# A change to a kernel

A Trainium2 kernel in Tile. Each change is traced through the code before it is run; then its result is given, and at the end why.

## The inputs

From the reference program:

~~~python
D_MODEL = 1024
BATCH = 1
SEQ = 256
DEPTH = 1
CHUNK = 64
N_META = 16
EPS = 1e-6
DN_HEADS = 8
DN_HEAD_DIM = 128
DN_QK = DN_HEADS * DN_HEAD_DIM
DN_V = DN_HEADS * DN_HEAD_DIM
CONV_WIDTH = 4
GLA_HEADS = 4
GLA_KEY_DIM = 128
GLA_VAL_DIM = 256
GLA_QK = GLA_HEADS * GLA_KEY_DIM
GLA_V = GLA_HEADS * GLA_VAL_DIM
GLA_RANK = 16
GLA_TAU = 16.0
N_GROUPS = 8
EXPERTS_PER_GROUP = 8
N_EXPERTS = N_GROUPS * EXPERTS_PER_GROUP
TOP_K = 2
D_EXPERT = 512
MOE_BLOCK = 256
IN_SPLITS = (DN_QK, DN_QK, DN_V, DN_V, DN_HEADS, DN_HEADS,
             GLA_QK, GLA_QK, GLA_V, GLA_V, GLA_RANK, D_MODEL, D_MODEL)
D_IN = sum(IN_SPLITS)
kernel_name = 'streaming_hybrid_deltanet_gla_hmoe'
_drawn_inputs = setup_inputs
def setup_inputs(seed: int = 0) -> dict:
    key = jax.random.key(seed)
    ks = jax.random.split(key, 24)
    def nrm(k, shape, scale):
        return jax.random.normal(k, shape, jnp.float32) * scale
    def gain(k, shape):
        return 1.0 + 0.05 * jax.random.normal(k, shape, jnp.float32)
    dt = jnp.exp(jax.random.uniform(ks[5], (DEPTH, DN_HEADS), jnp.float32,
                                    minval=float(np.log(1e-3)), maxval=float(np.log(1e-1))))
    return {
        'x': nrm(ks[0], (BATCH, SEQ, D_MODEL), 1.0),
        'meta_tokens': nrm(ks[1], (N_META, D_MODEL), 1.0),
        'norm_mix': gain(ks[2], (DEPTH, D_MODEL)),
        'w_in': nrm(ks[3], (DEPTH, D_MODEL, D_IN), D_MODEL ** -0.5),
        'conv_dn': nrm(ks[4], (DEPTH, CONV_WIDTH, DN_QK * 2 + DN_V), CONV_WIDTH ** -0.5),
        'a_log': jnp.log(jax.random.uniform(ks[6], (DEPTH, DN_HEADS), jnp.float32, minval=1.0, maxval=16.0)),
        'dt_bias': dt + jnp.log(-jnp.expm1(-dt)),
        'norm_head_dn': gain(ks[7], (DEPTH, DN_HEAD_DIM)),
        'w_proj_dn': nrm(ks[8], (DEPTH, DN_V, D_MODEL), DN_V ** -0.5),
        'w_alpha': nrm(ks[9], (DEPTH, GLA_RANK, GLA_QK), GLA_RANK ** -0.5),
        'b_alpha': nrm(ks[10], (DEPTH, GLA_QK), 0.1),
        'norm_head_gla': gain(ks[11], (DEPTH, GLA_VAL_DIM)),
        'w_proj_gla': nrm(ks[12], (DEPTH, GLA_V, D_MODEL), GLA_V ** -0.5),
        'w_out': nrm(ks[13], (DEPTH, D_MODEL, D_MODEL), D_MODEL ** -0.5),
        'norm_ffn': gain(ks[14], (DEPTH, D_MODEL)),
        'w_group': nrm(ks[15], (DEPTH, D_MODEL, N_GROUPS), D_MODEL ** -0.5),
        'b_group': nrm(ks[16], (DEPTH, N_GROUPS), 0.01),
        'w_router': nrm(ks[17], (DEPTH, D_MODEL, N_EXPERTS), D_MODEL ** -0.5),
        'b_router': nrm(ks[18], (DEPTH, N_EXPERTS), 0.01),
        'w1': nrm(ks[19], (DEPTH, N_EXPERTS, D_MODEL, D_EXPERT), D_MODEL ** -0.5),
        'w3': nrm(ks[20], (DEPTH, N_EXPERTS, D_MODEL, D_EXPERT), D_MODEL ** -0.5),
        'w2': nrm(ks[21], (DEPTH, N_EXPERTS, D_EXPERT, D_MODEL), D_EXPERT ** -0.5),
        'norm_final': gain(ks[22], (D_MODEL,)),
    }
def setup_inputs(seed=0):
    import zlib
    import numpy as np
    out = dict(_drawn_inputs(seed))
    spreads = {}
    factors = {'b_group': 5.026, 'b_router': 13.187, 'norm_head_gla': 2.69}
    for name, (base, spread) in spreads.items():
        noise = np.random.default_rng([zlib.crc32(name.encode()), seed]).standard_normal(out[name].shape)
        drawn = base * np.exp(spread * noise) if base else spread * noise
        out[name] = __import__('jax').numpy.asarray(drawn.astype(out[name].dtype))
    for name, factor in factors.items():
        out[name] = (out[name] * factor).astype(out[name].dtype)
    return out
~~~

## The kernel

This version passes the check below. Parts that the changes do not touch are left out, as marked.

~~~python
import math
from contextlib import ExitStack
import numpy as np
import concourse.bass as bass
import concourse.tile as tile
from concourse import mybir
from concourse.bass import ds
F32 = mybir.dt.float32
F32R = mybir.dt.float32r
BF16 = mybir.dt.bfloat16
I32 = mybir.dt.int32
AF = mybir.ActivationFunctionType
ALU = mybir.AluOpType
AX = mybir.AxisListType
PSUM = bass.MemoryType.PSUM
P = 128
D = 1024
KT = D // P
NX = 256
NM = 16
T = NX + NM
EPS = 1e-6
NEG = -30000.0
NE = 64
CAP = 32
ITEMS = 16
O_Q, O_K, O_V, O_Z, O_A, O_B = 0, 1024, 2048, 3072, 4096, 4104
O_GQ, O_GK, O_GV, O_R, O_LR, O_G1, O_G2 = 4112, 4624, 5136, 6160, 7184, 7200, 8224
def const_array():
# ... lines 30 to 32 left out
    def put(name, a):
        full = np.zeros((P, a.shape[1]), np.float32)
        full[:a.shape[0]] = a
        where[name] = (sum(c.shape[1] for c in cols), a.shape[1])
        cols.append(full)
# ... lines 38 to 58 left out
    cuts.append(sum(c.shape[1] for c in cols))
    put("slots", np.broadcast_to(1.0 + np.arange(P) % CAP, (P, P)))
    put("wt8", np.broadcast_to(8.0 - np.arange(8), (P, 8)))
    put("steps", np.broadcast_to(32.0 * np.arange(1, 8), (P, 7)))
    put("icode", np.broadcast_to((np.arange(64)[:, None] * 8 + np.arange(1, 8)[None, :] + 1).reshape(1, 448), (P, 448)))
    put("ecode", np.broadcast_to(256.0 * np.arange(64), (P, 64)))
    return np.concatenate(cols, 1).astype(np.float32), where, cuts
CONSTS, CW, (CUT1, CUT2) = const_array()
class Stop(Exception):
    pass
def build(tc, a, dbg=None, stop=None):
    nc = tc.nc
    V, S, G, PE = nc.vector, nc.scalar, nc.gpsimd, nc.tensor
    ctx = ExitStack()
    with ctx:
        _body(tc, a, dbg, stop, ctx, nc, V, S, G, PE)
def _body(tc, a, dbg, stop, ctx, nc, V, S, G, PE):
    def tap(name, ap):
        if dbg is not None and name in dbg:
            nc.sync.dma_start(dbg[name], ap)
    def stt(out, in0, scalar, in1, op0, op1, **kw):
        V.scalar_tensor_tensor(out, in0, scalar, in1, op0=op0, op1=op1, **kw)
    def ts(out, in0, s1, s2, op0, op1=None, eng=None, **kw):
        e = eng or V
        if op1 is None:
            e.tensor_scalar(out, in0, s1, None, op0=op0, **kw)
        else:
            e.tensor_scalar(out, in0, s1, s2, op0=op0, op1=op1, **kw)
    def tt(out, in0, in1, op, eng=None):
        (eng or V).tensor_tensor(out, in0, in1, op)
    def act(out, in_, func=AF.Copy, **kw):
        S.activation(out, in_, func, **kw)
    def mm(out, lhsT, rhs, start=True, stop=True, **kw):
        PE.matmul(out, lhsT, rhs, start=start, stop=stop, **kw)
    const = ctx.enter_context(tc.tile_pool(name="const", bufs=1))
    keep = ctx.enter_context(tc.tile_pool(name="keep", bufs=1))
    h = keep.tile([P, 2, D], F32, name="h")
    xv = a["x"].rearrange("b (t p) d -> p (b t) d", p=P)
    nc.sync.dma_start(h[:, 0], xv[:, 0])
    c1 = const.tile([P, CUT1], F32, name="c1")
    S.dma_start(c1, a["consts"][:, 0:CUT1])
    nc.sync.dma_start(h[:, 1], xv[:, 1])
    ctile = [(c1, 0, CUT1)]
    def C(name, rows=P):
        o, n = CW[name]
        for t, lo, hi in ctile:
            if lo <= o < hi:
                return t[:rows, o - lo:o - lo + n]
    ident, ones = C("ident"), C("ones")
    def power(out, x, name):
        n, w = x.shape
        G.tensor_tensor(out, x, C(name, n)[:, :w], ALU.pow)
    w1v = a["w1"][0].rearrange("e (p k) f -> e p k f", p=P)
    w3v = a["w3"][0].rearrange("e (p k) f -> e p k f", p=P)
    w2v = a["w2"][0].rearrange("e (j p) d -> e p j d", p=P)
    ring_free, ring = [], {}
    ring_n = [0]
    def ring_add(pool, n):
        for _ in range(n):
            ring_free.append((pool, f"ring{ring_n[0]}"))
            ring_n[0] += 1
    def ring_half(n):
        e, part, hf = n // 6, n // 2 % 3, n % 2
        if hf == 0:
            slot = ring_free.pop(0)
            ring[e, part] = (slot[0].tile([P, 4096], F32, name=slot[1], bufs=1), slot)
        t = ring[e, part][0]
        if part < 2:
            nc.sync.dma_start(t.rearrange("p (w k f) -> p w k f", w=2, k=4)[:, hf],
                              (w1v, w3v)[hf][e, :, 4 * part:4 * part + 4])
        else:
            nc.sync.dma_start(t.rearrange("p (j d) -> p j d", j=4)[:, 2 * hf:2 * hf + 2],
                              w2v[e, :, 2 * hf:2 * hf + 2])
    nload = [0]
    def ring_more(n=6 * NE):
        while n and nload[0] < 6 * NE and (nload[0] % 2 or ring_free):
            ring_half(nload[0])
            nload[0] += 1
            n -= 1
    def ring_take(e, part):
        t, slot = ring.pop((e, part))
        ring_free.append(slot)
        return t
    mx = ExitStack()
    acts = mx.enter_context(tc.tile_pool(name="acts", bufs=1))
    cm = acts.tile([P, CUT2 - CUT1], F32, name="cm")
    ctile.append((cm, CUT1, CUT2))
    small = acts.tile([P, 3 + 96 + 16], F32, name="small")
    convw = small[:, 3:99]
    tri = C("tri")
    wp = mx.enter_context(tc.tile_pool(name="wp", bufs=1))
    phase = ExitStack()
    late = [phase.enter_context(tc.tile_pool(name="dnp", bufs=1))]
    mr = ExitStack()
    xhl = mr.enter_context(tc.tile_pool(name="xhl", bufs=1, side="right"))
    wk = mr.enter_context(tc.tile_pool(name="wk", bufs=2, side="right"))
    pip = mx.enter_context(tc.tile_pool(name="pip", bufs=2, space=PSUM))
    pch = mx.enter_context(tc.tile_pool(name="pch", bufs=6, space=PSUM))
    def ps():
        return pch.tile([P, 512], F32, name="ch")
    def wt(shape, name, bufs=2, dt=F32):
        return wk.tile(shape, dt, name=name, bufs=bufs)
# ... lines 161 to 163 left out
    def lane(n):
        def f(shape, name, bufs=None, dt=F32):
            if name in slot_of:
                return wk.tile(shape, dt, name=f"lane{n}{slot_of[name]}", bufs=1)
            return wk.tile(shape, dt, name=name, bufs=2)
        f.n = n
        return f
    lanes = [lane(0), lane(1)]
    slabs = []
    units = []
    def add_units(src, off, n, mov, names):
        for i in range(n):
            if i % 2 == 0:
                slabs.append((src, off + i * P, min(256, (n - i) * P)))
            units.append(dict(name=names(i), slab=len(slabs) - 1, half=i % 2, mov=mov))
    slab_tile, slab_done = {}, [0]
    def slab_load(s):
        while slab_done[0] <= s and slab_done[0] < len(slabs):
            i = slab_done[0]
            src, off, n = slabs[i]
            t = wp.tile([P, KT, 256], F32, name="slab", bufs=2)
            nc.sync.dma_start(t[:, :, :n], src.rearrange("(k p) c -> p k c", p=P)[:, :, off:off + n])
            slab_tile[i] = t
            slab_done[0] += 1
            if ring_n[0]:
                ring_more(1)
    wsplit = {}
    def split(src_ap, n, key, eng):
        wh = wp.tile([P, KT, P], F32R, name="wh", bufs=3)
        wl = wp.tile([P, KT, P], F32R, name="wl", bufs=3)
        act(wh[:, :, :n], src_ap)
        tt(wl[:, :, :n], src_ap, wh[:, :, :n].bitcast(F32), ALU.subtract, eng=eng)
        wsplit[key] = (wh, wl)
    def prep(u):
        d = units[u]
        if "slab" not in d:
            split(wsp, P, u, V)
            return
        slab_load(d["slab"] + 1)
        t = slab_tile[d["slab"]]
        split(t[:, :, d["half"] * P:d["half"] * P + P], P, u, V)
    xh = xhl.tile([P, KT, T], F32R, name="xh")
    xl = xhl.tile([P, KT, T], F32R, name="xl")
    dnp = late[0]
    jk = dnp.tile([P, 4, 2, T], F32, name="kq", bufs=2).rearrange("p a b c -> p (a b c)")
    xm = dnp.tile([P, 4, 2, T], F32, name="kq", bufs=2).rearrange("p a b c -> p (a b c)")[:NM, :D]
    nc.sync.dma_start(xm, a["meta_tokens"])
    nmb = dnp.tile([P, 4, T], F32, name="vT", bufs=2).rearrange("p a b -> p (a b)")[:, :D]
    S.dma_start(nmb, a["norm_mix"].to_broadcast([P, D]))
# ... lines 213 to 215 left out
    wsp = dnp.tile([P, 4, T], F32, name="vT", bufs=2).rearrange("p a b -> p (a b)")[:, :D].rearrange("p (k c) -> p k c", k=KT)
    G.memset(wsp, 0.0)
    wiv = w_in.rearrange("(k p) c -> p k c", p=P)
    full = slice(0, T)
    xtok = slice(NM, T)
    for hb in range(2):
        o = hb * 4 * P
# ... lines 223 to 243 left out
    dtb = acts.tile([P, 8], F32, name="dtb")
    S.dma_start(dtb, a["dt_bias"].to_broadcast([P, 8]))
    alb = acts.tile([P, 8], F32, name="alb")
    S.dma_start(alb, a["a_log"].to_broadcast([P, 8]))
    wal = acts.tile([P, 512], F32, name="wal")
    S.dma_start(wal[64:80], a["w_alpha"][0])
    S.dma_start(wal[80:81], a["b_alpha"])
    nfp = const.tile([P, KT], F32, name="nfp")
    V.tensor_copy(nfp, small[:, 107:115])
    wr = acts.tile([P, KT, 72], F32, name="wr")
    with nc.allow_non_contiguous_dma(reason="router columns"):
        G.dma_start(wr[:, :, 0:8], a["w_group"][0].rearrange("(k p) c -> p k c", p=P))
        G.dma_start(wr[:, :, 8:72], a["w_router"][0].rearrange("(k p) c -> p k c", p=P))
    for k in range(KT):
        ts(wr[:, k], wr[:, k], small[:, 99 + k:100 + k], None, ALU.mult)
    brt = const.tile([P, 72], F32, name="brt")
    G.dma_start(brt[:, 0:8], a["b_group"].to_broadcast([P, 8]))
    G.dma_start(brt[:, 8:72], a["b_router"].to_broadcast([P, 64]))
    def load_x(src, n, col, which):
        ss, rs = wt([P, 1], "ss"), wt([P, 1], "rs")
        if which == 0:
            act(jk[:n, 0:D], src, AF.Square, accum_out=ss[:n])
        else:
            stt(jk[:n, D:2 * D], src, 1.0, src, ALU.mult, ALU.mult, accum_out=ss[:n])
        ts(rs[:n], ss[:n], 1.0 / D, EPS, ALU.mult, ALU.add)
        power(rs[:n], rs[:n], "mhalf")
        stt(src, src, rs[:n], nmb[:n], ALU.mult, ALU.mult)
        for k0 in range(0, KT, 4):
            p = ps()
            for k in range(4):
                PE.transpose(p[:, k * n:k * n + n], src[:, (k0 + k) * P:(k0 + k + 1) * P], ident[:n, :n])
            v = p[:, :4 * n].rearrange("p (k x) -> p k x", k=4)
            o = slice(k0, k0 + 4), slice(col, col + n)
            act(xh[:, o[0], o[1]], v)
            tt(xl[:, o[0], o[1]], v, xh[:, o[0], o[1]].bitcast(F32), ALU.subtract)
# ... lines 279 to 286 left out
    dn = (acts.tile([P, 8, NX], F32R, name="dnh"), acts.tile([P, 8, NX], F32R, name="dnl"))
    gl, tg = [], []
    Sdn = dnp.tile([P, 8, P], F32, name="Sdn")
    def silu2(out, src_ap, n):
        th = wt([P, T], "th", bufs=2)
        act(th[:, :n], src_ap, AF.Tanh, scale=0.5)
        stt(out, th[:, :n], 1.0, src_ap, ALU.add, ALU.mult)
    def conv_evac(p, out, c, lo):
        n = T - lo
        w = convw[:, 4 * c:4 * c + 4]
        acc = wt([P, T], "acc", bufs=2)
        act(acc[:, :n], p[:, lo:T], AF.Copy, scale=w[:, 3:4])
        for back in (1, 2, 3):
            b = max(0, back - lo)
            stt(acc[:, b:n], p[:, lo + b - back:T - back], w[:, 3 - back:4 - back], acc[:, b:n], ALU.mult, ALU.add)
        silu2(out, acc[:, :n], n)
    def evac(d, p):
        nm = d["name"]
# ... lines 305 to 319 left out
        elif kind == "z":
            z2[nm[1]] = dnp.tile([P, NX], F32, name="z2", bufs=6)
# ... lines 322 to 334 left out
        elif kind in ("g1", "g2"):
            act(tg[kind == "g2"][:, nm[1], :], p[:, :NX], AF.Tanh, scale=0.5)
        elif kind == "y1":
            stt(tg[0][:, nm[1], :], tg[0][:, nm[1], :], 1.0, p[:, :NX], ALU.add, ALU.mult)
# ... lines 339 to 346 left out
    def product(p, w, mv, k0, k1):
        wh, wl = w
        mh, ml = mv
        for k in range(k0, k1):
            mm(p, wh[:, k], mh(k), start=(k == 0), stop=False)
            mm(p, wh[:, k], ml(k), start=False, stop=False)
            mm(p, wl[:, k], mh(k), start=False, stop=(k == KT - 1))
    def moving(d):
        m = d["mov"]
        if m == "dn":
            return (lambda k: dn[0][:, k]), (lambda k: dn[1][:, k]), NX
        if m == "gla":
            return (lambda k: gl[0][:, k]), (lambda k: gl[1][:, k]), NX
        return (lambda k: xh[:, k, m]), (lambda k: xl[:, k, m]), m.stop - m.start
    def dense(u0, u1):
        for u in range(u0, u1):
# ... lines 363 to 366 left out
            if d["name"] == ("y1", 0):
# ... lines 368 to 371 left out
                rtp = ctx.enter_context(tc.tile_pool(name="rtp", bufs=1, side="right", reuse_waits="tile"))
                ring_add(ctx.enter_context(tc.tile_pool(name="ringa", bufs=1, side="right", reuse_waits="tile")), RING1)
# ... lines 374 to 377 left out
            if d["name"][0] in ("k", "v") and d["name"][1] % 4 == 0:
                b = d["name"][1] // 4
                if d["name"][0] == "k":
                    kq[b] = dnp.tile([P, 4, 2, T], F32, name="kq", bufs=2)
                else:
                    vT[b] = dnp.tile([P, 4, T], F32, name="vT", bufs=2)
            mh, ml, n = moving(d)
            p = pip.tile([P, T], F32, name="ip")
# ... lines 386 to 393 left out
    abT = acts.tile([P, T], F32, name="abT")
# ... lines 395 to 398 left out
    ga = acts.tile([P, 3, 8], F32, name="ga")
    be = acts.tile([P, 3, 8], F32, name="be")
    gc = acts.tile([P, 2, 8], F32, name="gc")
    egc = acts.tile([P, 2, 8], F32, name="egc")
    negegc = acts.tile([P, 2, 8], F32, name="negegc")
    ekd = acts.tile([P, 2, 8], F32, name="ekd")
    egl = acts.tile([P, 2, 8], F32, name="egl")
    gmk = acts.tile([P, 3, 2], F32, name="gmk")
    ekm = acts.tile([P, 2], F32, name="ekm")
    la = acts.tile([P, 3, 512], F32, name="la")
    def early(wt):
# ... lines 410 to 414 left out
        for c in range(3):
            q = ps()
            tok, n = (slice(NM + c * P, NM + c * P + P), P) if c < 2 else (slice(0, NM), NM)
            mm(q[:n], lrT[64:81, tok], wal[64:81])
            pl.append((q, n))
# ... lines 420 to 429 left out
        act(az, z, AF.Abs)
        act(az, az, AF.Exp, scale=-1.0)
        act(az, az, AF.Ln, bias=1.0)
        stt(az, z, 0.0, az, ALU.max, ALU.add)
        ea = wt([P, 8], "ea")
        act(ea, alb, AF.Exp)
        stt(ga, az, -1.0, ea[:, None, :].to_broadcast([P, 3, 8]), ALU.mult, ALU.mult)
        act(be, bb, AF.Exp, scale=-1.0)
        ts(be, be, 1.0, None, ALU.add)
        V.reciprocal(be, be)
        for c, (q, n) in enumerate(pl):
            t = wt([P, 512], "lat")
            act(t[:n], q[:n], AF.Abs)
            act(t[:n], t[:n], AF.Exp, scale=-1.0)
            act(t[:n], t[:n], AF.Ln, bias=1.0)
            stt(la[:n, c], q[:n], 0.0, t[:n], ALU.min, ALU.subtract)
# ... lines 446 to 472 left out
    X32 = [acts.tile([P, 4, 32], F32, name=f"X32{i}") for i in range(2)]
    X64 = [acts.tile([P, 4, 64], F32, name=f"X64{i}") for i in range(2)]
    for x in X32 + X64:
        G.memset(x, 0.0)
    def inverse(B, n, top, wt):
        W = n * P
        def fl(t):
            return t.rearrange("p n x -> p (n x)")
        def masked(name):
            t = wt([P, n, P], "Bs")
            tt(t, B, C(name)[:, None, :].to_broadcast([P, n, P]), ALU.mult, eng=G)
            return t
        Vv = wt([P, n, P], "Vv")
        Vt = wt([P, n, P], "Vt")
        b8 = masked("blk8")
        bc, ex = wt([P, n, 8], "bc"), wt([P, n, 8, 8], "ex")
        V.tensor_reduce(bc, b8.rearrange("p n (b i) -> p n i b", i=8), axis=AX.X, op=ALU.add)
        tt(ex, bc[:, :, None, :].to_broadcast([P, n, 8, 8]), mod8[:, None, :, None].to_broadcast([P, n, 8, 8]), ALU.mult)
        yield 2
        p = ps()
        mm(p[:, :n * 64], blk8, ex.rearrange("p n k i -> p (n k i)"))
        pl = p[:, :n * 64].rearrange("p (n k i) -> p n k i", n=n, k=8)
        vc, tm = wt([P, n, 8], "vc"), wt([P, n, 8], "tm")
# ... lines 496 to 508 left out
        for s in (8, 16):
            if s > top:
                break
            last = 2 * s > top
            px = ps()
            for m in range(n):
                mm(px[:, m * P:m * P + P], bs[:, m], Vt[:, m])
            X = wt([P, n, P], "X")
            act(fl(X), px[:, :W])
            if s == 8 and not last:
                bs = masked("lvl16")
            yield 1
            pv = ps()
            for m in range(n):
                mm(pv[:, m * P:m * P + P], X[:, m], Vv[:, m])
            if not last:
                pt = ps()
                for m in range(n):
# ... lines 527 to 531 left out
        if top < 64:
            return
        x3, x6 = X32[wt.n], X64[wt.n]
        px = ps()
# ... lines 536 to 550 left out
        for b in (32, 96):
            act(Vv[b - 32:b, :, b:b + 32], pv[b - 32:b, 0:32 * n].rearrange("p (n x) -> p n x", n=n), AF.Copy, scale=-1.0)
        yield 1
        px = ps()
# ... lines 555 to 564 left out
    def meta(b, wt):
# ... lines 566 to 579 left out
        km = wt([P, P], "mkm")
        act(km, p[:, 0:P], AF.Copy, scale=ekm[:, b:b + 1])
        dd = wt([P, P], "mdd")
        stt(dd, p[:, 3 * P:], gmk[:, 0, b:b + 1], C("negm"), ALU.subtract, ALU.min)
# ... lines 584 to 591 left out
        B = wt([P, 1, P], "mB")
# ... lines 593 to 599 left out
        vt = wt([P, P], "mvt")
        act(vt, p[:, :P], AF.Copy, scale=c)
        yield 1
        for hh in range(4):
# ... lines 604 to 607 left out
    def pair(hp, wt):
        h0 = 2 * hp
        b, i0 = h0 // 4, h0 % 4
        def K(hh, c):
            return kq[b][:, i0 + hh, 0, NM + c * P:NM + c * P + P]
        def Q(hh, c):
            return kq[b][:, i0 + hh, 1, NM + c * P:NM + c * P + P]
        def KQ(hh, c):
            return kq[b][:, i0 + hh, :, NM + c * P:NM + c * P + P]
        def VV(hh, c):
            return vT[b][:, i0 + hh, NM + c * P:NM + c * P + P]
        order = [(hh, c) for hh in range(2) for c in range(2)]
        def col(t, m):
            hh, c = order[m]
            return t[:, c, h0 + hh:h0 + hh + 1]
        def hc(t):
            return t[:, :, h0:h0 + 2].rearrange("p c x -> p x c")
        pk, pv, pq = ps(), ps(), ps()
        for m, (hh, c) in enumerate(order):
            PE.transpose(pk[:, m * P:m * P + P], K(hh, c), ident)
        for m, (hh, c) in enumerate(order):
            PE.transpose(pv[:, m * P:m * P + P], VV(hh, c), ident)
        for m, (hh, c) in enumerate(order):
            PE.transpose(pq[:, m * P:m * P + P], Q(hh, c), ident)
        kt = wt([P, 4, P], "kt")
# ... lines 633 to 654 left out
        pg = ps()
        for m, (hh, c) in enumerate(order):
            mm(pg[:, m * P:m * P + P], ga[:, c, h0 + hh:h0 + hh + 1].to_broadcast([P, P]), tri)
        dec = wt([P, 4, P], "dec")
# ... lines 659 to 667 left out
        B, QK = wt([P, 4, P], "B"), wt([P, 4, P], "QK")
        for m, (hh, c) in enumerate(order):
            stt(B[:, m], pkk[hh][:, c, 0], c4[:, m:m + 1], dec[:, m], ALU.mult, ALU.mult)
        for hh in range(2):
# ... lines 672 to 676 left out
        for c in range(2):
# ... lines 678 to 683 left out
            for hh in range(2):
                m = 2 * hh + c
                stt(r[:, hh], p[:, hh * 256:hh * 256 + P], col(negegc, m), vr[:, m], ALU.mult, ALU.add)
                act(qs[:, hh], p[:, hh * 256 + P:hh * 256 + 256], AF.Copy, scale=col(egc, m))
            yield 1
            p = ps()
# ... lines 690 to 692 left out
            for hh in range(2):
                m = 2 * hh + c
                act(vt[:, hh], p[:, hh * P:hh * P + P], AF.Copy, scale=c4[:, m:m + 1])
                if c == 0:
                    ts(vk[:, hh], p[:, hh * P:hh * P + P], cek[:, m:m + 1], None, ALU.mult)
# ... lines 698 to 708 left out
            yield 1
        sso, sc = wt([P, 4], "sso"), wt([P, 4], "sc")
        for m in range(4):
            act(junk, o[:, m], AF.Square, accum_out=sso[:, m:m + 1])
        tt(sc, rq, rq, ALU.mult)
        tt(sc, sc, sso, ALU.mult)
        ts(sc, sc, 1.0 / P, EPS, ALU.mult, ALU.add)
        power(sc, sc, "mhalf")
        tt(sc, sc, rq, ALU.mult)
        for m in range(4):
            ts(o[:, m], o[:, m], sc[:, m:m + 1], None, ALU.mult)
        yield 2
        p = ps()
# ... lines 722 to 729 left out
    half = acts.tile([P, 3], F32, name="half")
# ... lines 731 to 733 left out
    for i in range(2):
        t = acts.tile([P, 2, P], F32, name=f"attz{i}")
        G.memset(t, 0.0)
        attz.append(t)
    triu = acts.tile([P, P], I32, name="triu")
    V.tensor_copy(triu, tri)
    def gla(hd, wt):
        q, k = gla_in["q", hd], gla_in["k", hd]
        v0, v1 = gla_in["v", hd, 0], gla_in["v", hd, 1]
        fs = slice(hd * P, hd * P + P)
        p = ps()
        for c in range(2):
# ... lines 746 to 751 left out
        for c in range(2):
            for f, v in enumerate((v0, v1)):
                PE.transpose(pv[:, (2 * c + f) * P:(2 * c + f + 1) * P], v[:, NM + c * P:NM + c * P + P], ident)
        act(vt.rearrange("p a b x -> p (a b x)"), pv)
        vm = wt([NM, 2, P], "gvm")
        pm = ps()
        for f, v in enumerate((v0, v1)):
            PE.transpose(pm[:NM, f * P:f * P + P], v[:, 0:NM], ident)
        act(vm.rearrange("p b x -> p (b x)"), pm[:NM, :256])
        bx = bs[:, NM:].rearrange("p (c s) -> p c s", s=64)
        bp = bs[:, NM:].rearrange("p (c s) -> p c s", s=P)
        E = wt([P, 1040], "gE")
# ... lines 764 to 769 left out
        kx = wt([P, NX], "gkx")
        act(kx, E[:, 256:512], AF.Exp, scale=-1.0)
        act(E, E, AF.Exp)
        el = wt([P, 2], "gel")
# ... lines 774 to 805 left out
        po = ps()
        mm(po[:, 0:256], at[:, 0], vt[:, 0], start=True, stop=False)
        mm(po[:, 0:256], E[:, 0:P], S1, start=False, stop=True)
        mm(po[:, 256:512], at[:, 1], vt[:, 1], start=True, stop=False)
        mm(po[:, 256:512], E[:, P:256], S2, start=False, stop=True)
        ss, sc = wt([P, 2], "gss"), wt([P, 2], "gsc")
        junk = wt([P, 256], "gj")
        for c in range(2):
            act(junk, po[:, c * 256:c * 256 + 256], AF.Square, accum_out=ss[:, c:c + 1])
        ts(sc, ss, 1.0 / (P * 256), EPS, ALU.mult, ALU.add)
        power(sc, sc, "mhalf")
        ts(sc, sc, P ** -0.5, None, ALU.mult)
        o = wt([P, 2, 256], "go")
        for c in range(2):
            ts(o[:, c], po[:, c * 256:c * 256 + 256], sc[:, c:c + 1], None, ALU.mult)
        yield 2
        while not gl:
# ... lines 823 to 834 left out
    waiting = [(early, (), {("s", 0)}, ("early",))]
# ... lines 836 to 859 left out
    def late_phase():
        phase.close()
        p = mx.enter_context(tc.tile_pool(name="glp", bufs=1, reuse_waits="tile"))
        gl.extend([p.tile([P, 8, NX], F32R, name="glh"), p.tile([P, 8, NX], F32R, name="gll")])
        tg.extend([p.tile([P, 8, NX], F32, name="tg1"), p.tile([P, 8, NX], F32, name="tg2")])
    def drain(*names):
        while not set(names) <= emitted:
            tick[0] += 1
            step_chains()
# ... lines 869 to 879 left out
    hph = rtp.tile([P, 2, KT, P], F32R, name="hph")
    hpl = rtp.tile([P, 2, KT, P], F32R, name="hpl")
    ssp = rtp.tile([P, 2, 4], F32, name="ssp")
    lgp = [ps(), ps()]
    for s in range(4):
        slab_load(min(s0 + s + 1, s0 + 3))
        p = [pip.tile([P, T], F32, name="ip") for _ in range(2)]
        for kh in range(2):
            wh, wl = wp.tile([P, 4, 256], F32R, name="wh", bufs=3), wp.tile([P, 4, 256], F32R, name="wl", bufs=3)
            src = slab_tile[s0 + s][:, 4 * kh:4 * kh + 4]
            act(wh, src)
            tt(wl, src, wh.bitcast(F32), ALU.subtract)
            for t in range(2):
                o = p[t][:, 0:256]
                for k in range(4):
                    kk = 4 * kh + k
                    th, tl = mg[0][:, kk, t * P:t * P + P], mg[1][:, kk, t * P:t * P + P]
                    mm(o, th, wh[:, k], start=(kk == 0), stop=False)
                    mm(o, th, wl[:, k], start=False, stop=False)
                    mm(o, tl, wh[:, k], start=False, stop=(kk == KT - 1))
        pt = ps()
        for t in range(2):
# ... lines 902 to 905 left out
        hT = rtp.tile([P, 2, NX], F32, name="hT", bufs=2)
        act(hT, pt.rearrange("p (k x) -> p k x", k=2))
        for k in range(2):
            for t in range(2):
                mm(lgp[t][:, 0:72], hT[:, k, t * P:t * P + P], wr[:, 2 * s + k], start=(s == 0 and k == 0), stop=(s == 3 and k == 1))
        for t in range(2):
            hs = h[:, t, s * 256:s * 256 + 256]
            junk = rtp.tile([P, 256], F32, name="junk", bufs=1)
            act(junk, hs, AF.Square, accum_out=ssp[:, t, s:s + 1])
            v = hs.rearrange("p (d k) -> p k d", k=KT)
            o = hph[:, t, :, 32 * s:32 * s + 32]
            act(o, v)
            tt(hpl[:, t, :, 32 * s:32 * s + 32], v, o.bitcast(F32), ALU.subtract)
    rst = const.tile([P, 2], F32, name="rst")
# ... lines 920 to 922 left out
    lg = const.tile([P, 2, 72], F32, name="lg")
# ... lines 924 to 927 left out
    if stop == "mixer":
        return
    mo = ctx.enter_context(tc.tile_pool(name="mo", bufs=1, reuse_waits="tile"))
    w2p = ctx.enter_context(tc.tile_pool(name="w2p", bufs=2, reuse_waits="tile"))
    pm = ctx.enter_context(tc.tile_pool(name="pm", bufs=1, space=PSUM, reuse_waits="tile"))
    c2 = mo.tile([P, CONSTS.shape[1] - CUT2], F32, name="c2")
# ... lines 934 to 936 left out
    def rt(shape, name):
        return mo.tile(shape, F32, name=name)
    def rmax(out, x):
        V.tensor_reduce(out, x, axis=AX.X, op=ALU.max)
    b8 = [P, 2, 8]
    wt8 = C2("wt8")[:, None, :].to_broadcast(b8)
    def first_max(x, name):
        m, q, i = rt([P, 2], name + "m"), rt(b8, name + "q"), rt([P, 2], name + "i")
        rmax(m, x)
        tt(q, x, m[:, :, None].to_broadcast(b8), ALU.is_equal)
        tt(q, q, wt8, ALU.mult)
        rmax(i, q)
        tt(q, q, i[:, :, None].to_broadcast(b8), ALU.is_equal)
        return m, q
    g8 = lg[:, :, 0:8]
    gm, ohg = first_max(g8, "g")
# ... lines 953 to 963 left out
    def spread(out, x):
        tt(out.rearrange("p t (g e) -> p t g e", g=8), ohg[:, :, :, None].to_broadcast(b88),
           x[:, :, None, :].to_broadcast(b88), ALU.mult)
    spread(oh, o12)
    prk = pm.tile([P, 512], F32, name="misc")
    mm(prk[:, 0:64], C("strict"), oh[:, 0])
    mm(prk[:, 64:128], ones, oh[:, 0], start=True, stop=False)
    mm(prk[:, 64:128], C("strict"), oh[:, 1], start=False, stop=True)
    mm(prk[:, 128:192], ones, oh[:, 0], start=True, stop=False)
    mm(prk[:, 128:192], ones, oh[:, 1], start=False, stop=True)
    rp = rt([P, 2, 64], "rp")
    stt(rp, prk[:, 0:128].rearrange("p (t e) -> p t e", t=2), 1.0, oh, ALU.add, ALU.mult)
# ... lines 976 to 997 left out
        tt(eo, eo, ec, ALU.mult)
        V.tensor_reduce(cd, eo, axis=AX.X, op=ALU.add)
    over = rt([P, 64, 7], "over")
    tt(over, cnt[:, :, None].to_broadcast([P, 64, 7]), C2("steps")[:, None, :].to_broadcast([P, 64, 7]), ALU.is_gt)
    nit, niti = rt([P, 1], "nit"), mo.tile([P, 1], I32, name="niti")
    V.tensor_reduce(nit, over.rearrange("p a b -> p (a b)"), axis=AX.X, op=ALU.add)
    V.tensor_copy(niti, nit)
    ov = over.rearrange("p a b -> p (a b)")
    tt(ov, ov, C2("icode"), ALU.mult)
    items, itemi = rt([P, ITEMS], "items"), mo.tile([P, ITEMS], I32, name="itemi")
    V.max(items[:, 0:8], ov)
    V.match_replace(out=ov, in_to_replace=items[:, 0:8], in_values=ov, imm_value=0.0)
    V.max(items[:, 8:16], ov)
    ts(items, items, 1.0, 1.0, ALU.max, ALU.subtract)
    V.tensor_copy(itemi, items)
    ts(itemi, itemi, 3, None, ALU.arith_shift_right)
    ts(items, items, 32.0, None, ALU.mult)
    ring_add(ctx.enter_context(tc.tile_pool(name="ringb", bufs=1, side="right", reuse_waits="tile")), RING2)
    ring_more()
    acc = pm.tile([P, 2, 2, 512], F32, name="acc")
    slots = C("slots")
    rg = rt([P, 2, 64, 2], "rg")
    V.tensor_copy(rg[:, :, :, 0], rst[:, :, None].to_broadcast([P, 2, 64]))
    V.tensor_copy(rg[:, :, :, 1], gate)
    XG, WOT, SC = {}, {}, {}
    def gather(xg, ohs, n):
        for k0 in range(0, KT, 512 // n):
            kn = min(KT, 512 // n)
            p = pm.tile([P, 512], F32, name="misc")
            for k in range(kn):
                o = p[:, k * n:k * n + n]
                for t in range(2):
                    mm(o, hph[:, t, k0 + k], ohs[:, t], start=(t == 0), stop=False)
                    mm(o, hpl[:, t, k0 + k], ohs[:, t], start=False, stop=(t == 1))
            tt(xg[:, k0:k0 + kn], p[:, :kn * n].rearrange("p (k x) -> p k x", k=kn),
               nfp[:, k0:k0 + kn, None].to_broadcast([P, kn, n]), ALU.mult)
            yield
    def group(g):
        es = slice(GR * g, GR * g + GR)
        ohs = w2p.tile([P, 2, GR * CAP], F32R, name="ohs")
        orep = w2p.tile([P, 2, GR, P], F32, name="orep", bufs=1)
        for t in range(2):
            tt(ohs[:, t].rearrange("p (e s) -> p e s", e=GR), rp[:, t, es][:, :, None].to_broadcast([P, GR, CAP]),
               slots[:, None, :CAP].to_broadcast([P, GR, CAP]), ALU.is_equal)
        XG[g] = w2p.tile([P, KT, GR * CAP], F32, name="xg")
        yield from gather(XG[g], ohs, GR * CAP)
        for t in range(2):
            tt(orep[:, t], rp[:, t, es][:, :, None].to_broadcast([P, GR, P]), slots[:, None, :].to_broadcast([P, GR, P]), ALU.is_equal)
        p = pm.tile([P, 512], F32, name="misc")
        for e in range(GR):
            for t in range(2):
                mm(p[:, 2 * e:2 * e + 2], orep[:, t, e], rg[:, t, GR * g + e], start=(t == 0), stop=(t == 1))
        SC[g] = w2p.tile([P, GR, 2], F32, name="sc")
        V.tensor_copy(SC[g], p[:, 0:2 * GR].rearrange("p (e c) -> p e c", c=2))
        yield
        for e0 in range(0, GR, 2):
            p = pm.tile([P, 512], F32, name="misc")
            for e in range(2):
                for t in range(2):
                    PE.transpose(p[:, (2 * e + t) * P:(2 * e + t + 1) * P], orep[:, t, e0 + e], ident)
            WOT[g, e0] = w2p.tile([P, 2, 2, P], F32, name="wot", bufs=4)
            act(WOT[g, e0], p.rearrange("p (e t x) -> p e t x", e=2, t=2))
            yield
    def up(xg, pieces, cols, sc):
        ph = pm.tile([P, 512], F32, name="h13")
        for k in range(KT):
            w = pieces[k // 4].rearrange("p (w k f) -> p w k f", w=2, k=4)
            for j in range(4):
                mm(ph[32 * j:32 * j + 32, 0:256], xg[:, k, cols], w[:, :, k % 4, j * P:j * P + P],
                   start=(k == 0), stop=(k == KT - 1))
        sl = w2p.tile([P, P], F32, name="sl")
        act(sl, ph[:, 0:P], AF.Silu, scale=sc[:, 0:1])
        hid = w2p.tile([P, P], F32, name="hid")
        stt(hid, ph[:, P:256], sc[:, 0:1], sl, ALU.mult, ALU.mult)
        return hid
    def turn(hid):
        p = pm.tile([P, 512], F32, name="misc")
        PE.transpose(p[:, 0:P], hid, ident)
        hT = w2p.tile([P, P], F32, name="hT")
        V.tensor_copy(hT, p[:, 0:P])
        return hT
    def down(hT, w2t, sc):
        py = pm.tile([P, 1024], F32, name="y")
        w = w2t.rearrange("p (j d) -> p j d", j=4)
        for j in range(4):
            for hf in range(2):
                mm(py[32 * j:32 * j + 32, hf * 512:hf * 512 + 512], hT[:, 32 * j:32 * j + 32], w[:, j, hf * 512:hf * 512 + 512])
        ys = w2p.tile([P, 1024], F32, name="ys")
        act(ys[:, 0:512], py[:, 0:512], AF.Copy, scale=sc[:, 1:2])
        ts(ys[:, 512:1024], py[:, 512:1024], sc[:, 1:2], None, ALU.mult)
        return ys
    def back(out, wot, ys, start, stop):
        for t in range(2):
            for hf in range(2):
                mm(out[:, t, hf], wot[:, t], ys[:, hf * 512:hf * 512 + 512], start=start, stop=stop)
    def overflow():
        n_over = nc.values_load(niti[0:1, 0:1], min_val=0, max_val=ITEMS - 1)
        with tc.For_i(0, n_over) as it:
            ex = nc.values_load(itemi[0:1, ds(it, 1)], engines=(mybir.EngineType.SP,), min_val=0, max_val=NE - 1)
            tiles = [ring_free[i][0].tile([P, 4096], F32, name=ring_free[i][1], bufs=1) for i in range(3)]
            for i in range(2):
                v = tiles[i].rearrange("p (w k f) -> p w k f", w=2, k=4)
                for w, src in enumerate((w1v, w3v)):
                    nc.sync.dma_start(v[:, w], src[ds(ex, 1), :, 4 * i:4 * i + 4].rearrange("o p k f -> (o p) k f"))
            nc.sync.dma_start(tiles[2].rearrange("p (j d) -> p j d", j=4), w2v[ds(ex, 1)].rearrange("o p j d -> (o p) j d"))
            dd = w2p.tile([P, 2, 2], F32, name="dd", bufs=1)
            base = items[:, ds(it, 1)]
            ts(dd[:, 0], cd1, base, None, ALU.subtract)
            ts(dd[:, 1], cd2, base, None, ALU.subtract)
            o1_, o2_ = (w2p.tile([P, 2, P], F32, name=n, bufs=1) for n in ("ov1", "ov2"))
            gt = w2p.tile([P, 2, 2], F32, name="ogt", bufs=1)
            ohs = w2p.tile([P, 2, GR * CAP], F32R, name="ohs")
            p, q = pm.tile([P, 512], F32, name="misc"), pm.tile([P, 512], F32, name="h13")
            for t in range(2):
                ts(o1_[:, t], slots, dd[:, 0, t:t + 1], None, ALU.is_equal)
                ts(o2_[:, t], slots, dd[:, 1, t:t + 1], None, ALU.is_equal)
                mm(q[:, 0:1], o1_[:, t], p1[:, t:t + 1], start=(t == 0), stop=False)
                mm(q[:, 0:1], o2_[:, t], p2[:, t:t + 1], start=False, stop=(t == 1))
            V.tensor_copy(gt[:, 0, 1:2], q[:, 0:1])
            q = pm.tile([P, 512], F32, name="h13")
            for t in range(2):
                tt(o1_[:, t], o1_[:, t], o2_[:, t], ALU.add)
                mm(q[:, 0:1], o1_[:, t], rst[:, t:t + 1], start=(t == 0), stop=(t == 1))
            V.tensor_copy(gt[:, 0, 0:1], q[:, 0:1])
            for t in range(2):
                V.tensor_copy(ohs[:, t, 0:CAP], o1_[:, t, 0:CAP])
                PE.transpose(p[:, t * P:t * P + P], o1_[:, t], ident)
            wot = w2p.tile([P, 2, 2, P], F32, name="wot", bufs=4)
            V.tensor_copy(wot[:, 0], p[:, 0:256].rearrange("p (t x) -> p t x", t=2))
            xg = w2p.tile([P, KT, GR * CAP], F32, name="xg")
            for _ in gather(xg[:, :, 0:CAP], ohs[:, :, 0:CAP], CAP):
                pass
            hid = up(xg, tiles[0:2], slice(0, CAP), gt[:, 0])
            ys = down(turn(hid), tiles[2], gt[:, 0])
            for t in range(2):
                py = pm.tile([P, 1024], F32, name="y")
                for hf in range(2):
                    mm(py[:, hf * 512:hf * 512 + 512], wot[:, 0, t], ys[:, hf * 512:hf * 512 + 512])
                tt(h[:, t], h[:, t], py, ALU.add)
    for _ in group(0):
        pass
    nxt = iter(())
    last = None
    for e in range(NE):
        g, i = divmod(e, GR)
        if i == 0:
            for _ in nxt:
                pass
            nxt = group(g + 1) if g + 1 < NE // GR else iter(())
        a0, a1 = ring_take(e, 0), ring_take(e, 1)
        hid = up(XG[g], (a0, a1), slice(CAP * i, CAP * i + CAP), SC[g][:, i])
        if last is not None:
            back(acc, *last, start=(e == 1), stop=False)
        hT = turn(hid)
        for _ in range(2):
            next(nxt, None)
        c0 = ring_take(e, 2)
        ys = down(hT, c0, SC[g][:, i])
        last = (WOT[g, i // 2 * 2][:, i % 2], ys)
        if e == OVER:
            overflow()
        ring_more()
        if e == NE - 2:
            for t in range(2):
                for hf in range(2):
                    mm(acc[:, t, hf], ident, h[:, t, hf * 512:hf * 512 + 512], start=False, stop=False)
    nfin = w2p.tile([P, D], F32, name="ys")
    S.dma_start(nfin, a["norm_final"][None, :].to_broadcast([P, D]))
    back(acc, *last, start=False, stop=True)
    for t in range(2):
        o = w2p.tile([P, D], F32, name="xg")
        ht = acc[:, t].rearrange("p a b -> p (a b)")
        ss = w2p.tile([P, 1], F32, name="rss")
        act(o, ht, AF.Square, accum_out=ss)
        ts(ss, ss, 1.0 / D, EPS, ALU.mult, ALU.add)
        power(ss, ss, "mhalf")
        stt(o, ht, ss, nfin, ALU.mult, ALU.mult)
        nc.sync.dma_start(a["out"][t * P:t * P + P], o)
GR = 4
OVER = -1
RING1 = 4
RING2 = 4
def layout(i):
    f = np.float32
    small = np.concatenate([
        i["norm_head_dn"][0].reshape(1, P).T, i["norm_head_gla"][0].reshape(2, P).T,
        i["conv_dn"][0].reshape(4, 24, P).transpose(2, 1, 0).reshape(P, 96),
        i["norm_ffn"][0].reshape(KT, P).T, i["norm_ffn"][0].reshape(P, KT)], 1)
    out = {k: np.ascontiguousarray(v) for k, v in i.items() if k not in ("norm_head_dn", "norm_head_gla", "conv_dn", "norm_ffn")}
    out["small"] = np.ascontiguousarray(small)
    out["consts"] = CONSTS
    return out
_SHAPE = (1, NX, D)
def kernel(**inputs):
    import concourse.bacc as bacc
    from concourse.bass_utils import run_bass_kernel_spmd
    arrays = layout({k: np.asarray(v) for k, v in inputs.items()})
    nc = bacc.Bacc("TRN2", target_bir_lowering=False, num_devices=1)
    a = {k: nc.dram_tensor(k, v.shape, mybir.dt.from_np(v.dtype), kind="ExternalInput").ap() for k, v in arrays.items()}
    a["out"] = nc.dram_tensor("out", (NX, D), F32, kind="ExternalOutput").ap()
    with tile.TileContext(nc) as tc:
        build(tc, a)
    r = run_bass_kernel_spmd(nc, [arrays], core_ids=[0])
    return r.results[0]["out"].reshape(_SHAPE)
~~~

## The check

Each version is built for the chip and then run in the instruction-level simulator with its race detector on. The run must end, and the outputs must be finite and agree with the reference within bounds. A version can fail by a data race, a semaphore race, a deadlock, NaN or inf, wrong values, a read of memory that it has not written, or a refusal by the build. The simulator fills memory that was never written with NaN and refuses most reads of bytes that still belong to an earlier tile. Tile gives a tile its slot at its first write; tiles of one tag take their slots in the order in which the code first writes them, while other ready work may be reordered; a deadlock over slots is found when the kernel is built. The race detector takes semaphore waits and drains, with what follows from them, as order. Queue order serves between TensorE's matmuls and transposes, except in the row-tile case below; on another engine it does not order a compute instruction's write after an earlier compute instruction's read, whatever the distance. It also counts as data races, when nothing orders them, two engines on one PSUM bank and 32-partition quadrant, reads included; two matmuls from different row tiles of one tiling mode into one bank and quadrant; and two Pool instructions in which different Q7 cores both read or both write the same 16 partitions, the cores being counted from each operand's start partition. A wait on an engine's compute instruction covers its earlier compute instructions. Most reads of SBUF or PSUM bytes last written under another tensor's name are refused, padding included.

## Change 1, to the kernel above

~~~diff
--- before.py
+++ after.py
@@ -1065,6 +1065,8 @@
             for j in range(4):
                 mm(ph[32 * j:32 * j + 32, 0:256], xg[:, k, cols], w[:, :, k % 4, j * P:j * P + P],
                    start=(k == 0), stop=(k == KT - 1))
+        return swiglu(ph, sc)
+    def swiglu(ph, sc):
         sl = w2p.tile([P, P], F32, name="sl")
         act(sl, ph[:, 0:P], AF.Silu, scale=sc[:, 0:1])
         hid = w2p.tile([P, P], F32, name="hid")
@@ -1076,16 +1078,20 @@
         hT = w2p.tile([P, P], F32, name="hT")
         V.tensor_copy(hT, p[:, 0:P])
         return hT
+    def down_mm(py, hT, w, j):
+        for hf in range(2):
+            mm(py[32 * j:32 * j + 32, hf * 512:hf * 512 + 512], hT[:, 32 * j:32 * j + 32], w[:, hf * 512:hf * 512 + 512])
+    def scaled(py, sc):
+        ys = w2p.tile([P, 1024], F32, name="ys")
+        act(ys[:, 0:512], py[:, 0:512], AF.Copy, scale=sc[:, 1:2])
+        ts(ys[:, 512:1024], py[:, 512:1024], sc[:, 1:2], None, ALU.mult)
+        return ys
     def down(hT, w2t, sc):
         py = pm.tile([P, 1024], F32, name="y")
         w = w2t.rearrange("p (j d) -> p j d", j=4)
         for j in range(4):
-            for hf in range(2):
-                mm(py[32 * j:32 * j + 32, hf * 512:hf * 512 + 512], hT[:, 32 * j:32 * j + 32], w[:, j, hf * 512:hf * 512 + 512])
-        ys = w2p.tile([P, 1024], F32, name="ys")
-        act(ys[:, 0:512], py[:, 0:512], AF.Copy, scale=sc[:, 1:2])
-        ts(ys[:, 512:1024], py[:, 512:1024], sc[:, 1:2], None, ALU.mult)
-        return ys
+            down_mm(py, hT, w[:, j], j)
+        return scaled(py, sc)
     def back(out, wot, ys, start, stop):
         for t in range(2):
             for hf in range(2):
@@ -1094,12 +1100,6 @@
         n_over = nc.values_load(niti[0:1, 0:1], min_val=0, max_val=ITEMS - 1)
         with tc.For_i(0, n_over) as it:
             ex = nc.values_load(itemi[0:1, ds(it, 1)], engines=(mybir.EngineType.SP,), min_val=0, max_val=NE - 1)
-            tiles = [ring_free[i][0].tile([P, 4096], F32, name=ring_free[i][1], bufs=1) for i in range(3)]
-            for i in range(2):
-                v = tiles[i].rearrange("p (w k f) -> p w k f", w=2, k=4)
-                for w, src in enumerate((w1v, w3v)):
-                    nc.sync.dma_start(v[:, w], src[ds(ex, 1), :, 4 * i:4 * i + 4].rearrange("o p k f -> (o p) k f"))
-            nc.sync.dma_start(tiles[2].rearrange("p (j d) -> p j d", j=4), w2v[ds(ex, 1)].rearrange("o p j d -> (o p) j d"))
             dd = w2p.tile([P, 2, 2], F32, name="dd", bufs=1)
             base = items[:, ds(it, 1)]
             ts(dd[:, 0], cd1, base, None, ALU.subtract)
@@ -1127,8 +1127,21 @@
             xg = w2p.tile([P, KT, GR * CAP], F32, name="xg")
             for _ in gather(xg[:, :, 0:CAP], ohs[:, :, 0:CAP], CAP):
                 pass
-            hid = up(xg, tiles[0:2], slice(0, CAP), gt[:, 0])
-            ys = down(turn(hid), tiles[2], gt[:, 0])
+            ph = pm.tile([P, 512], F32, name="h13")
+            for k in range(KT):
+                wo = w2p.tile([P, 1024], F32, name="ys")
+                for w, src in enumerate((w1v, w3v)):
+                    nc.sync.dma_start(wo[:, 512 * w:512 * w + 512], src[ds(ex, 1), :, k].rearrange("o p f -> (o p) f"))
+                for j in range(4):
+                    mm(ph[32 * j:32 * j + 32, 0:256], xg[:, k, 0:CAP], wo.rearrange("p (w f) -> p w f", w=2)[:, :, j * P:j * P + P],
+                       start=(k == 0), stop=(k == KT - 1))
+            hT = turn(swiglu(ph, gt[:, 0]))
+            py = pm.tile([P, 1024], F32, name="y")
+            for j in range(4):
+                wo = w2p.tile([P, 1024], F32, name="ys")
+                nc.sync.dma_start(wo, w2v[ds(ex, 1), :, j].rearrange("o p d -> (o p) d"))
+                down_mm(py, hT, wo, j)
+            ys = scaled(py, gt[:, 0])
             for t in range(2):
                 py = pm.tile([P, 1024], F32, name="y")
                 for hf in range(2):
@@ -1174,7 +1187,7 @@
         stt(o, ht, ss, nfin, ALU.mult, ALU.mult)
         nc.sync.dma_start(a["out"][t * P:t * P + P], o)
 GR = 4
-OVER = -1
+OVER = 8
 RING1 = 4
 RING2 = 4
 def layout(i):
~~~

### Trace

1. The diff, hunk by hunk.
 - `up` is cut after its matmuls and returns `swiglu(ph, sc)`. Tags `h13`, `sl`, `hid`.
 - `down` is divided into `down_mm(py, hT, w, j)` and `scaled(py, sc)`. Tags `y` (two PSUM banks) and `ys`.
 - `overflow` loses its three ring tiles and the five DMAs that fill them.
 - `overflow` gets eight `wo` tiles of tag `ys` for w1/w3 rows k = 0..7, then four more for w2 rows j = 0..3, with `ph` in `h13` and `py` in `y`.
 - `OVER` goes from -1 to 8, so `if e == OVER: overflow()` now runs once, in the middle of the expert loop.

2. Does the `up`/`swiglu` division alter an ordinary expert? The silu activation reads `ph[:, 0:P]` with `sc[:, 0:1]`, then `stt` forms `hid`, in the former order. `swiglu` is a local function defined before any call runs. Nothing changes here.

3. Does `down` still index w2 correctly? `w[:, j]` is [P, 1024], and `down_mm` slices 0:512 and 512:1024 of it. For j = 3 it writes `py[96:128]` from `hT[:, 96:128]`, the same operands as before.

4. Are the new weight views right? `w1v` is e, p, k, f, so `src[ds(ex,1), :, k]` is [1, 128, 512], which becomes [128, 512]. Two of these fill `wo` columns 0..511 and 512..1023. With w=2, f=512, the view `[:, :, j*P:j*P+P]` gives [128, 2, 128], or 256 columns, matching `ph[32j:32j+32, 0:256]`. At k=0 `start` is true, at k=7 `stop` is true. For w2, `w2v[ds(ex,1), :, j]` gives [128, 1024], the whole tile. Every byte read was loaded under its own tile's name.

5. PSUM: `misc` 1 bank, `h13` 1, `y` 2, `acc` 2*2*512 fp32 = 4 banks, in all 8. The overflow body uses the same tags at bufs=1. `q` (second) is read by the copy to `gt[:, 0, 0:1]` before `ph` is first written. `p` is read by the `wot` copy before `gather` takes `misc`. The first `py` is read in `scaled` before the next `y` tile. Inside the body these tags can advance.

6. `OVER = 8` places a loop between live tiles, so each shared `w2p` tag needs its live tiles counted at that point. The pool has bufs=2 by default. At e=8, `divmod(8, 4)` = (2, 0). Since i is 0, `for _ in nxt` finishes group(2), and `nxt = group(3)`. Then `up(XG[2], ...)` runs, `back` uses expert 7's `ys`, and `next(nxt, None)` is called twice.

7. What do those two calls run? In group(3), `ohs` is written, `XG[3]` is made, and `gather(XG[3], ohs, 128)` starts. 512 // 128 = 4, so its loop has k0 = 0 and k0 = 4, one yield each. The first call writes `xg[:, 0:4]` and yields; the second writes `xg[:, 4:8]` and yields. `XG[3]` is therefore fully written before `overflow()`.

8. Live tiles per tag at the call:
 - `ohs`: group 3's has had all its reads in the two gather trips; it can be released.
 - `wot`, bufs=4: `WOT[2,0]` and `WOT[2,2]` remain. `WOT[1,2]` had its last read in the `back` of e=8, so a slot exists.
 - `sc`: overflow uses `gt`, tag `ogt`, so there is no demand.
 - `orep`: group 3 writes it only after the gather, and overflow does not use it.
 - `ys`: `last` holds expert 8's tile, still to be read by `back` at e=9.
 - `xg`, bufs=2: `XG[2]` and `XG[3]`.

9. Does `ys` stop on its own? Expert 7's slot is free; expert 8's is held. Each `wo` is released after its matmuls. The `back` that reads expert 8's tile needs no new tile, so it can be scheduled before the loop and free that slot. Under strict alternation the second `wo` would wait for expert 8's tile. The printed code does not settle whether `ys` holds the loop up, so no verdict rests on it.

10. Does `xg` have a slot? `XG[2]` is read by `up(XG[2], ...)` at e = 9, 10 and 11, all after the overflow call. `XG[3]` is read at e = 12..15. Both slots are occupied. The overflow body has `xg = w2p.tile([P, KT, GR * CAP], F32, name="xg")`, the same tag, and its first write is the `tt` in `gather(xg[:, :, 0:CAP], ...)`. That third tile needs the release of `XG[2]` or `XG[3]`, with either slot policy.

11. Could the scheduler escape by reordering? Putting off `XG[3]` is excluded: tiles of one tag are first written in code order, and `XG[3]` comes before overflow's `xg`. Bringing `up` of e=9 forward would need its `h13` tile first written before overflow's two `q` tiles and `ph`, all of tag `h13` with bufs=1; code order excludes that too. So `up(9)` waits for the overflow body, and the body waits for `up(9..11)`. The cycle closes.

12. Would a zero trip count help? `n_over` comes from `nc.values_load` with `min_val=0`, a runtime value. The body is built and given its slots whatever that value is, so the build meets the cycle even if no expert exceeds 32 tokens.

13. Other suspicions at e=8. `h` is updated in the body and injected into `acc` by identity at e=62, later, so the sum includes the overflow. `acc` was started at e=1 and the body writes only other banks. The removed ring tiles took with them only their own DMA waits. dense, early, evac and others are partly left out, but none touches `w2p`.

14. Weighing: the values, shapes and banks of the new body hold. The `xg` tag needs three live tiles in two slots at the point where `OVER = 8` puts the loop, on every schedule, and this is met when the kernel is built. `ys` pressure is a weaker second candidate of the same kind. The forecast is a slot deadlock found at the build.

Verdict before the run: it deadlocks (chance of passing: 6 in 100).

### Result

The version deadlocked.

~~~text
DeadlockException: Deadlock detected!
Tile orep_6684 (needed by I-6790, InstTensorTensor from kernel.py::88) is waiting for a slot of tag 'orep' (without tag= or offset=, a tile's tag is its name) of pool 'w2p' (bufs=1); all of that tag's slots are held by orep_6158.
Tile xg_6276 (needed by I-6224, BassTileLoopBlock from kernel.py::1101) is waiting for a slot of tag 'xg' (without tag= or offset=, a tile's tag is its name) of pool 'w2p' (bufs=2); all of that tag's slots are held by xg_5829, xg_6161.
Tile ring3_6490 (needed by I-6491, InstDMACopy from kernel.py::130) is waiting for a slot of tag 'ring3' (without tag= or offset=, a tile's tag is its name) of pool 'ringa' (bufs=1); all of that tag's slots are held by ring3_6040.
Tile ring4_6493 (needed by I-6494, InstDMACopy from kernel.py::127) is waiting for a slot of tag 'ring4' (without tag= or offset=, a tile's tag is its name) of pool 'ringb' (bufs=1); all of that tag's slots are held by ring4_6043.
Tile ring5_6496 (needed by I-6497, InstDMACopy from kernel.py::127) is waiting for a slot of tag 'ring5' (without tag= or offset=, a tile's tag is its name) of pool 'ringb' (bufs=1); all of that tag's slots are held by ring5_6103.
Tile ring6_6563 (needed by I-6564, InstDMACopy from kernel.py::130) is waiting for a slot of tag 'ring6' (without tag= or offset=, a tile's tag is its name) of pool 'ringb' (bufs=1); all of that tag's slots are held by ring6_6106.
Tile ring7_6566 (needed by I-6567, InstDMACopy from kernel.py::127) is waiting for a slot of tag 'ring7' (without tag= or offset=, a tile's tag is its name) of pool 'ringb' (bufs=1); all of that tag's slots are held by ring7_6109.
Tile ring0_6569 (needed by I-6570, InstDMACopy from kernel.py::127) is waiting for a slot of tag 'ring0' (without tag= or offset=, a tile's tag is its name) of pool 'ringa' (bufs=1); all of that tag's slots are held by ring0_6404.
[cut]
~~~

## Trying a fix

Step 10 found it: `xg_6276`, needed by loop block I-6224, waits while `xg_5829` (XG[2]) and `xg_6161` (XG[3]) hold both slots. `OVER = 8` sets this off. The loop belongs after a group's last `up`; e=11 needs no added SBUF. The message is cut.

~~~diff
--- before.py
+++ after.py
@@ -1188,5 +1188,5 @@
         nc.sync.dma_start(a["out"][t * P:t * P + P], o)
 GR = 4
-OVER = 8
+OVER = 11
 RING1 = 4
 RING2 = 4
~~~

At e=11 the last read of `XG[2]` precedes the loop, and `XG[4]` comes later, so `xg` has a slot. `WOT[2,0]` was last read at e=10, which leaves one of four `wot` slots. Expert 11's `ys` is still held unless its `back` is scheduled first. That, and a loop never built before, are the remaining risks; passing is likely. Chance of passing: 77 in 100.

The patched version passed the check.

The pass confirms that `overflow()` gets its slots at expert 11, with all twelve `wo` tiles kept; the patched version was not run on a chip. The patch cures the fault and adds no order of its own; it gives up only the place after expert 8. The pass does not tell how many trips ran.

## Why change 1 failed

The rule that decides: a tile keeps its slot until its last use, and tiles of one tag are first written in code order. The second half is stated in the check; the first fits the held slots that the message lists. Before the change `OVER = -1` matched no expert, so the loop was never built, and inside the expert loop the two `xg` slots had to serve only the current group and the prefetched one.

On a chip. The build stops while the instructions are being ordered, so no program exists and nothing reaches a chip.

The trace in hindsight. The forecast was right. Step 10 decided it by counting the live `xg` tiles, and step 11 closed the cycle through `h13`. Step 12's claim that the trip count is no help is borne out, since the build stopped.

Step 6 is false where it says "`for _ in nxt` finishes group(2)". Group 2 yields five times (two gather trips, one `sc`, two `wot`); the calls at experts 4 and 5 take four, and those at expert 6 take the fifth and end it. Nothing is left at expert 8, and the finding does not depend on it.

Step 9's doubt is settled in its outcome: the patched version passed with expert 11's `ys` still to be read after the loop in code order.

To carry over. When a loop is placed among software-pipelined groups and borrows their tags, count for each tag the tiles written before it whose later reads cannot be moved ahead of it, prefetched groups included, and add at least the most that the body must hold at one time. Here expert 11, the last of its group, leaves one `xg` slot free, and expert 8, the first, does not.
